# A change to a kernel

A Trainium2 kernel in Tile. Each change is traced through the code before it is run; then its result is given, and at the end why.

## The inputs

From the reference program:

~~~python
D_MODEL = 1024
BATCH = 1
SEQ = 1024
DEPTH = 2
GRID_W = 64
CTX_LEN = 256
N_MIXERS = 3
N_HEADS = 16
N_KV_HEADS = 4
HEAD_DIM = D_MODEL // N_HEADS
Q_PER_KV = N_HEADS // N_KV_HEADS
QKV_DIM = (N_HEADS + 2 * N_KV_HEADS) * HEAD_DIM
ATTN_SCALE = HEAD_DIM ** -0.5
ROPE_THETA = 10000.0
BLOCK_Q = 128
WINDOW = 128
NA_WIN_H = 8
NA_WIN_W = 16
N_GROUPS = 4
EXPERTS_PER_GROUP = 8
N_EXPERTS = N_GROUPS * EXPERTS_PER_GROUP
TOP_K_IN_GROUP = 2
EXPERT_HIDDEN = D_MODEL // 2
MOE_BLOCK = 128
NORM_EPS = 1e-6
NEG_INF = -1e30
N_A_LAYERS = (DEPTH + N_MIXERS - 1) // N_MIXERS
N_B_LAYERS = (DEPTH + N_MIXERS - 2) // N_MIXERS
N_C_LAYERS = DEPTH // N_MIXERS
kernel_name = 'hybrid_dit_window_dense_natten_hmoe'
_drawn_inputs = setup_inputs
def setup_inputs(seed: int = 0) -> dict:
    key = jax.random.key(seed)
    ks = jax.random.split(key, 24)
    def nrm(k, shape, s):
        return jax.random.normal(k, shape, jnp.float32) * s
    d, f, hd = D_MODEL, EXPERT_HIDDEN, N_HEADS * HEAD_DIM
    return {
        'x': nrm(ks[0], (BATCH, SEQ, d), 1.0),
        'c': nrm(ks[1], (BATCH, d), 1.0),
        'ctx': nrm(ks[2], (BATCH, CTX_LEN, d), 1.0),
        'c_ctx': nrm(ks[3], (d,), 1.0),
        'w_ada': nrm(ks[4], (DEPTH, d, 6 * d), 0.5 * d ** -0.5),
        'b_ada': nrm(ks[5], (DEPTH, 6 * d), 0.02),
        'g_attn': 1.0 + nrm(ks[6], (DEPTH, d), 0.05),
        'w_qkv': nrm(ks[7], (DEPTH, d, QKV_DIM), d ** -0.5),
        'w_o': nrm(ks[8], (DEPTH, hd, d), hd ** -0.5),
        'sink_a': nrm(ks[9], (N_A_LAYERS, N_HEADS), 1.0),
        'gq_b': 1.0 + nrm(ks[10], (N_B_LAYERS, HEAD_DIM), 0.05),
        'gk_b': 1.0 + nrm(ks[11], (N_B_LAYERS, HEAD_DIM), 0.05),
        'rpb_c': nrm(ks[12], (N_C_LAYERS, N_HEADS, 2 * NA_WIN_H - 1, 2 * NA_WIN_W - 1), 0.5),
        'g_ffn': 1.0 + nrm(ks[13], (DEPTH, d), 0.05),
        'w_group': nrm(ks[14], (DEPTH, d, N_GROUPS), d ** -0.5),
        'b_group': nrm(ks[15], (DEPTH, N_GROUPS), 0.01),
        'w_router': nrm(ks[16], (DEPTH, d, N_EXPERTS), d ** -0.5),
        'b_router': nrm(ks[17], (DEPTH, N_EXPERTS), 0.01),
        'w_gate': nrm(ks[18], (DEPTH, N_EXPERTS, d, f), d ** -0.5),
        'w_up': nrm(ks[19], (DEPTH, N_EXPERTS, d, f), d ** -0.5),
        'w_down': nrm(ks[20], (DEPTH, N_EXPERTS, f, d), f ** -0.5),
        'g_final': 1.0 + nrm(ks[21], (d,), 0.05),
    }
def setup_inputs(seed=0):
    import zlib
    import numpy as np
    out = dict(_drawn_inputs(seed))
    spreads = {}
    factors = {'g_attn': 6.578,
     'sink_a': 8.0,
     'gq_b': 8.0,
     'gk_b': 8.0,
     'b_group': 8.0,
     'b_router': 6.091}
    for name, (base, spread) in spreads.items():
        noise = np.random.default_rng([zlib.crc32(name.encode()), seed]).standard_normal(out[name].shape)
        drawn = base * np.exp(spread * noise) if base else spread * noise
        out[name] = __import__('jax').numpy.asarray(drawn.astype(out[name].dtype))
    for name, factor in factors.items():
        out[name] = (out[name] * factor).astype(out[name].dtype)
    return out
~~~

## The kernel

This version passes the check below. Parts that the changes do not touch are left out, as marked.

~~~python
from contextlib import ExitStack
import numpy as np
import concourse.bass as bass
import concourse.tile as tile
from concourse import mybir
from concourse.bass import ds
from concourse.masks import make_identity
F32 = mybir.dt.float32
F32R = mybir.dt.float32r
BF16 = mybir.dt.bfloat16
I32 = mybir.dt.int32
U32 = mybir.dt.uint32
# ... lines 13 to 17 left out
P = 128
D = 1024
KD = D // P
SEQ = 1024
CTX = 256
NLAT = SEQ // P
NCTX = CTX // P
NT = NLAT + NCTX
H = 16
KV = 4
HD = 64
# ... lines 29 to 34 left out
def rope_tables():
# ... lines 36 to 38 left out
    quarter = HD // 4
# ... lines 40 to 46 left out
def run(steps):
    while True:
        try:
            next(steps)
        except StopIteration as end:
            return end.value
def together(*many):
    many = list(many)
    while many:
        for g in list(many):
            try:
                next(g)
# ... lines 59 to 63 left out
    def tile(self, shape, dt, name, **kw):
        return self.tiles[name] if name in self.tiles else self.pool.tile(shape, dt, name=name, **kw)
class Kernel:
# ... lines 67 to 73 left out
    def pool(self, ctx, name, bufs=1, **kw):
        return ctx.enter_context(self.tc.tile_pool(name=name, bufs=bufs, reuse_waits="tile", **kw))
    def run(self):
        with ExitStack() as ctx:
            self.cp = self.pool(ctx, "consts")
            self.dram = self.pool(ctx, "scratch", space=DRAM)
            self.consts()
            self.mod = [self.scratch(f"mod{i}", [2, 6 * D], F32) for i in range(2)]
            self.x1 = [self.scratch(f"x1_{i}", [NT * P, D], F32) for i in range(2)]
            self.x2 = self.scratch("x2", [SEQ, D], F32)
            self.hf = [self.scratch(f"hf{i}", [NT * P, D], F32) for i in range(2)]
            self.y = [self.scratch(f"y{i}", [2 * NT * P, D], F32) for i in range(2)]
            self.lst = [self.scratch(f"lst{i}", [NT * P * NE, 4], I32) for i in range(2)]
            self.hT = [[self.scratch(f"hT{i}_{t}", [P, 2 * KD * P], F32) for t in range(NT)] for i in range(2)]
            self.qT = [[self.scratch(f"qT{i}_{t}", [P, 2, H * P], F32) for t in range(NT)] for i in range(2)]
            self.oT = [[self.scratch(f"oT{i}_{t}", [P, KD * P], F32) for t in range(NT)] for i in range(2)]
            for i in range(2):
                self.layer(i)
            self.final()
    def consts(self):
# ... lines 94 to 96 left out
        self.identR = cp.tile([P, P], F32R, name="identR")
        nc.vector.tensor_copy(self.identR, self.identF)
# ... lines 99 to 124 left out
        self.cos = cp.tile([P, NLAT, HD], F32, name="cos")
        nc.scalar.dma_start(self.cos, A["rope_cos"].rearrange("(t p) d -> p t d", p=P))
        self.sin = cp.tile([P, NLAT, HD], F32, name="sin")
# ... lines 128 to 146 left out
        self.sink = cp.tile([P, H], F32, name="sink")
        nc.scalar.dma_start(self.sink, bass.AP(tensor=sk.tensor, offset=sk.offset, ap=[[0, P], [1, H]]))
        self.sink3 = cp.tile([65, H], BF16, name="sink3")
        nc.vector.memset(self.sink3, 0.0)
        part = cp.tile([65, H], BF16, name="sinkp")
        for r in range(3):
            nc.vector.tensor_copy(part, self.sink[:65])
            nc.vector.tensor_copy(self.sink3[32 * r:32 * r + 1], part[32 * r:32 * r + 1])
            nc.vector.tensor_tensor(self.sink[:65], self.sink[:65], part, op=OP.subtract)
# ... lines 156 to 164 left out
    def ada_start(self):
        nc, tc, A = self.nc, self.tc, self.A
        with tc.tile_pool(name="c2p", bufs=1) as sb, tc.tile_pool(name="c2q", bufs=1, space=PSUM) as ps:
# ... lines 168 to 175 left out
    def ada_block(self, i, B, wp, sb, ps):
        nc, A = self.nc, self.A
        w_ada, b_ada = A["w_ada"], A["b_ada"]
        st = {}
        def step(k):
            if k == 0:
                st["pm"] = ps.tile([P, 512], F32, name="pm", bufs=1)
                st["b"] = sb.tile([P, 512], F32, name="bA", bufs=1)
                for g in range(4):
                    nc.sync.dma_start(st["b"][32 * g:32 * g + 2],
# ... lines 186 to 189 left out
            for g in range(4):
                nc.tensor.matmul(st["pm"][32 * g:32 * g + 2, :], lhsT=self.cT[:, k:2 * KD:KD],
                                 rhs=w[:, g * 512:(g + 1) * 512], start=(k == 0), stop=(k == KD - 1),
                                 tile_position=(0, 32 * g))
            if k == KD - 1:
                m = sb.tile([P, 512], F32, name="mA", bufs=1)
                for g in range(4):
                    r = slice(32 * g, 32 * g + 2)
                    nc.vector.tensor_tensor(m[r], st["pm"][r], st["b"][r], op=OP.add)
                    nc.sync.dma_start(self.mod[i][:, B * 2048 + g * 512:B * 2048 + (g + 1) * 512], m[r])
        return [lambda k=k: step(k) for k in range(KD)]
    def split(self, hi, lo, src):
        self.nc.scalar.activation(hi, src, AF.Copy)
        self.nc.vector.tensor_tensor(lo, src, hi.bitcast(F32), op=OP.subtract)
# ... lines 204 to 230 left out
    def head_rms(self, pool, q, nh, gb):
        nc = self.nc
        q3 = q.rearrange("p (h d) -> p h d", d=HD)
        sq = pool.tile([P, nh * HD], F32, name="sq", bufs=1)
        nc.scalar.activation(sq, q, AF.Square)
        yield
        ss = pool.tile([P, nh], F32, name="ssh")
        nc.vector.tensor_reduce(ss, sq.rearrange("p (h d) -> p h d", d=HD), axis=AX.X, op=OP.add)
        yield
        r = self.rstd(pool, ss, HD, nh, "rstdh")
        yield
        nc.vector.tensor_tensor(q3, q3, r[:, :, None].to_broadcast([P, nh, HD]), op=OP.mult)
        yield
        nc.gpsimd.tensor_tensor(q3, q3, gb[:, None, :].to_broadcast([P, nh, HD]), op=OP.mult)
    def rope(self, pool, q, t, nh, name):
        nc = self.nc
        r = pool.tile([P, nh * HD], F32, name=name)
        s = pool.tile([P, nh * HD], F32, name="sq", bufs=1)
        v = lambda a: a.rearrange("p (h d) -> p h d", d=HD)
        cb = self.cos[:, t, None, :].to_broadcast([P, nh, HD])
        nc.gpsimd.tensor_tensor(v(r), v(q), cb, op=OP.mult)
        w = lambda a, j: a.rearrange("p (h c j d) -> p h c j d", c=2, j=2, d=16)[:, :, :, j, :]
        for j in range(2):
            sb = self.sin[:, t, :].rearrange("p (c j d) -> p c j d", c=2, j=2)[:, None, :, j, :]
            nc.vector.tensor_tensor(w(s, j), w(q, 1 - j), sb.to_broadcast([P, nh, 2, 16]), op=OP.mult)
        yield
        nc.vector.tensor_tensor(r, r, s, op=OP.add)
        return r
    def layer(self, i):
        with ExitStack() as c3, ExitStack() as c4:
          with ExitStack() as ctx:
            kvp = self.pool(ctx, f"kv{i}")
            self.KT = kvp.tile([P, 2, KV, NT * P], F32R, name="KT")
            self.V = kvp.tile([P, NT, KV * HD], F32, name="V")
# ... lines 265 to 271 left out
            with ExitStack() as c2:
                self.wq = [None, None]
                half = lambda b: self.pool(c2, f"wq{i}_{b}").tile([P, 2, KD // 2, H * HD], F32R, name="wq")
# ... lines 275 to 290 left out
    def worow(self, i, c):
        src = self.A["w_o"][i].rearrange("(q s j d) n -> q s d j n", q=2, s=2, j=4, d=HD)
# ... lines 293 to 316 left out
    def combine(self, i, t, pool, gt):
# ... lines 318 to 322 left out
        yield
        nc.scalar.activation(y[:, 0, :], y[:, 0, :], AF.Copy, scale=self.wts[i][:, t, 0:1])
        yield
        nc.vector.scalar_tensor_tensor(y[:, 1, :], y[:, 1, :], self.wts[i][:, t, 1:2], y[:, 0, :],
                                       op0=OP.mult, op1=OP.add)
        yield
        nc.gpsimd.tensor_tensor(y[:, 1, :], y[:, 1, :], gt, op=OP.mult)
        yield
        nc.vector.tensor_tensor(x, x, y[:, 1, :], op=OP.add)
        return x
    def keys(self, i):
        nc, tc, A = self.nc, self.tc, self.A
        with ExitStack() as ctx:
            wp = self.pool(ctx, f"kw{i}", side="right")
            st = self.pool(ctx, f"kst{i}", 2, side="right")
# ... lines 338 to 341 left out
            if i:
                gk = self.bcast(wp, A["gk_b"][0], HD, "gk")
                gt = [self.bcast(wp, self.mod[0][v, 5 * D:6 * D], D, f"gt{v}") for v in range(2)]
            def load(t):
                v = int(t >= NLAT)
                if i == 0:
                    x = sb.tile([P, D], F32, name="x")
                    src = A["ctx"][0, (t - NLAT) * P:(t - NLAT + 1) * P, :] if v else A["x"][0, t * P:(t + 1) * P, :]
                    nc.sync.dma_start(x, src)
                else:
                    x = yield from self.combine(0, t, sb, gt[v])
# ... lines 353 to 355 left out
                yield
            def norm(t):
# ... lines 358 to 363 left out
                yield
                r = self.rstd(sb, ss, D, 1, "rstd")
                yield
                nc.vector.tensor_scalar(X[t], x, r, None, op0=OP.mult)
                yield
            def turn(t):
                v = int(t >= NLAT)
                x = X.pop(t)
# ... lines 372 to 376 left out
                yield
# ... lines 378 to 384 left out
                yield
                HL[t] = hl = sb.tile([P, 2, KD, P], F32R, name="hl")
                nc.scalar.activation(hl[:, 0], h, AF.Copy)
                yield
# ... lines 389 to 391 left out
                yield
            def product(t):
                hl = HL.pop(t)
                pk = ps.tile([P, 512], F32, name="pk")
                for k in range(KD):
                    self.mm3(pk, hl, w, k, slice(0, 512), k == 0, k == KD - 1)
                    if k % 2:
                        yield
                PK[t] = pk
            def post(t):
                v = int(t >= NLAT)
                pk = PK.pop(t)
                nc.scalar.activation(self.V[:, t, :], pk[:, KV * HD:], AF.Copy)
                kk = sb.tile([P, KV * HD], F32, name="kk")
                nc.scalar.activation(kk, pk[:, :KV * HD], AF.Copy)
                yield
                if i:
                    yield from self.head_rms(sb, kk, KV, gk)
                    yield
                if not v:
                    kk = yield from self.rope(sb, kk, t, KV, "kr")
                    yield
                k2 = sb.tile([P, 2, KV, 2, HD], F32R, name="k2")
                kb = kk.rearrange("p (h d) -> p h d", d=HD)[:, :, None, :].to_broadcast([P, KV, 2, HD])
                nc.vector.tensor_copy(k2[:, 0], kb)
                c = 1 if i else 2
                nc.vector.tensor_tensor(k2[:, 1, :, :c], kb[:, :, :c], k2[:, 0, :, :c].bitcast(F32), op=OP.subtract)
                if i:
                    nc.vector.tensor_copy(k2[:, 1, :, 1, :8], self.ones8[:, None, :].to_broadcast([P, KV, 8]))
                K2[t] = k2
                yield
            def turn_keys(t):
                k2 = K2.pop(t)
                pT = ps.tile([P, 2, KV, P], F32R, name="pT", bufs=1)
                for a in range(2):
                    m = 72 if a and i else P
                    for g in range(KV):
                        nc.tensor.transpose(pT[:m, a, g, :], k2[:, a, g].rearrange("p c d -> p (c d)")[:, :m], self.identR)
                    yield
                    nc.scalar.activation(self.KT[:m, a, :, t * P:(t + 1) * P], pT[:m, a].bitcast(F32), AF.Copy)
                yield
            if i == 0:
                run(load(0))
                run(load(1))
                run(norm(0))
                run(turn(0))
                w = self.load_split(wp, st, A["w_qkv"][i][:, H * HD:], 2 * KV * HD, "wkv")
                run(norm(1))
                run(turn(1))
                for t in range(NT):
                    if t + 2 < NT:
                        run(load(t + 2))
                    run(product(t))
                    if t + 2 < NT:
                        run(norm(t + 2))
                        run(turn(t + 2))
                    run(post(t))
                    run(turn_keys(t))
                    if 1 <= t <= KD:
                        self.load_wq(i, st, t - 1)
                return
            stages = ((turn, 1), (product, 0), (turn_keys, -2), (post, -1), (norm, 2), (load, 3))
            for t in range(-3, NT + 2):
                if t == -1:
                    w = self.load_split(wp, st, A["w_qkv"][i][:, H * HD:], 2 * KV * HD, "wkv")
                together(*[f(t + d) for f, d in stages if 0 <= t + d < NT])
                if 1 <= t <= 4:
                    self.load_wq(i, st, t - 1)
    def load_wq(self, i, stage, k, name="raw"):
        raw = stage.tile([P, H * HD], F32, name=name)
        self.nc.sync.dma_start(raw, self.A["w_qkv"][i][k * P:(k + 1) * P, :H * HD])
        w = self.wq[k // 4]
        self.split(w[:, 0, k % 4, :], w[:, 1, k % 4, :], raw)
    def queries(self, i):
        nc, tc, A = self.nc, self.tc, self.A
        nq = NT if i == 0 else NLAT
        with ExitStack() as ctx:
            wp = self.pool(ctx, f"qc{i}")
            sb = self.pool(ctx, f"qb{i}", 2)
            ps = self.pool(ctx, f"qp{i}", 2, space=PSUM)
            if i:
# ... lines 473 to 478 stand in the diff
            def load(t):
                HL[t] = sb.tile([P, 2, KD, P], F32R, name="hl")
                nc.sync.dma_start(HL[t].rearrange("p a k n -> p (a k n)").bitcast(F32), self.hT[i][t])
            def product(t):
                hl = HL.pop(t)
                PQ[t] = pq = ps.tile([P, D], F32, name="pq")
                for k in range(KD):
# ... lines 486 to 491 stand in the diff
                return q
# ... lines 493 to 503 stand in the diff
                    nc.tensor.matmul(S[:, :m], lhsT=self.first_q[rot][:, h, :], rhs=self.KT[:, 0, h // 4, c:c + m],
                                     start=True, stop=True)
                    nc.vector.tensor_reduce(tops[:, h, c // 512:c // 512 + 1], S[:, :m], axis=AX.X, op=OP.max, negate=True)
            if i:
                tops = wp.tile([P, 8, 3], F32, name="tops")
# ... lines 509 to 524 stand in the diff
                        qt = self.fqp.tile([P, 2, D], F32, name=f"fq{rot}")
# ... lines 526 to 532 stand in the diff
        nc = self.nc
        st = {}
        def norm():
            if i:
# ... lines 537 to 556 stand in the diff
            yield parts(rot)
            for b in range(0, H, nh):
                yield turn(rot, b)
    def attention(self, i):
        nc, tc = self.nc, self.tc
        nq = NT if i == 0 else NLAT
        G = 4 if i == 0 else 2
        width = 1024 if i == 0 else 1536
        with ExitStack() as ctx:
            sb = self.pool(ctx, f"ab{i}", 2)
            ps = self.pool(ctx, f"ap{i}", 2, space=PSUM)
            bg = []
            if i == 0:
                wada = self.pool(ctx, "adaw", 2)
                for a, B in ((0, 1), (0, 2), (1, 0), (1, 1), (1, 2)):
                    bg += self.ada_block(a, B, wada, sb, ps)
            order = [0, nq - 1] + list(range(1, nq - 1))
            units = [(t, 2 * pair + s, g0, j) for t in order for pair in range(2) for g0 in range(0, 4, G)
                     for s in range(2) for j in range(G)]
            QT, OT, PTS, PR, SOFT = {}, {}, {}, {}, {}
            def keytiles(t):
                if t >= NLAT:
                    return []
                return list(range(max(0, t - 1), min(NLAT, t + 2))) if i == 0 else list(range(NLAT))
            place = lambda rot: sb.tile([P, H, P], F32R, name=f"qt{rot}")
            def load(t):
                for rot in range(2 if t < NLAT else 1):
                    QT[t, rot] = place(rot)
                    nc.sync.dma_start(QT[t, rot].rearrange("p h n -> p (h n)").bitcast(F32), self.qT[i][t][:, rot, :])
            def scores(u):
                t, kv, g0, j = u
                h = kv * 4 + g0 + j
                kt = keytiles(t)
                nr = len(kt) * P
                nk = nr + CTX
                off = 512 - nr if i == 0 else 0
                st = {}
                def rot(c):
                    if c == 0:
                        st["S"] = ps.tile([P, width], F32, name="S")
                    S = st["S"]
                    k0 = kt[0] * P + c
                    n = min(512, nr - c)
                    if i == 0:
                        m0 = kt[0] - t + 1
                        nc.tensor.matmul(S[:, off:off + nr], lhsT=self.identB,
                                         rhs=self.mask[:, m0:m0 + len(kt), :].rearrange("p a n -> p (a n)"),
                                         start=True, stop=False)
                    for a in range(2):
                        nc.tensor.matmul(S[:, off + c:off + c + n], lhsT=QT[t, 1][:, h, :],
                                         rhs=self.KT[:, a, kv, k0:k0 + n], start=(a == 0 and i == 1), stop=(a == 1))
                def last():
                    if not nr:
                        st["S"] = ps.tile([P, width], F32, name="S")
                    S = st["S"]
                    for a in range(2):
                        nc.tensor.matmul(S[:, off + nr:off + nk], lhsT=QT[t, 0][:, h, :],
                                         rhs=self.KT[:, a, kv, SEQ:SEQ + CTX], start=(a == 0), stop=(a == 1))
                    if i == 0:
                        nc.tensor.matmul(S[:, off + nk:off + nk + 1], lhsT=self.onesB[:65, :],
                                         rhs=self.sink3[:, h:h + 1], start=True, stop=True)
                    S = S[:, off:off + nk + 1 - i]
                    s4 = sb.tile([P, 2], F32, name="s4", bufs=5)
                    st.update(S=S, nm=s4[:, 0:1], su=s4[:, 1:2])
                def top():
                    nc.vector.tensor_reduce(st["nm"], st["S"], axis=AX.X, op=OP.max, negate=True)
                def expo():
                    st["p"] = sb.tile([P, nk + 1 - i], F32, name="p", bufs=5)
                    nc.scalar.activation(st["p"], st["S"], AF.Exp, bias=st["nm"], accum_out=st["su"])
                def norm():
                    nc.vector.reciprocal(st["su"], st["su"])
                    nc.vector.tensor_scalar(st["p"][:, :nk], st["p"][:, :nk], st["su"], None, op0=OP.mult)
                    PR[u] = st["p"]
                SOFT[u] = (top, expo, norm)
                return [lambda c=c: rot(c) for c in range(0, nr, 512)] + [last]
            def transposes(u):
                t, kv, g0, j = u
                tiles = keytiles(t) + [NLAT, NLAT + 1]
                n = len(tiles)
                cuts = {2: [0, 2], 4: [0, 2, 4], 5: [0, 3, 5], 10: [0, 4, 8, 10]}[n]
# ... lines 637 to 640 left out
                p = PR.pop(u)
                PT = PTS[g, s]
                def part(a):
                    lo, hi = cuts[a], cuts[a + 1]
                    pT = ps.tile([P, 4, P], F32, name="pT", bufs=2 if i == 0 else 1)
                    for c in range(lo, hi):
                        nc.tensor.transpose(pT[:, c - lo, :], p[:, c * P:(c + 1) * P], self.identF)
                    out[a] = pT
                def evict(a):
                    lo, hi = cuts[a], cuts[a + 1]
                    dst = PT[:, lo:hi, j * P:(j + 1) * P]
                    if i and a == 1:
                        nc.vector.tensor_copy(dst, out[a][:, :hi - lo, :])
                    else:
                        nc.scalar.activation(dst, out[a][:, :hi - lo, :], AF.Copy)
# ... lines 656 to 658 left out
                return [(lambda a=a: part(a), lambda a=a: evict(a)) for a in range(len(cuts) - 1)]
            def values(g, tiles):
                t, pair, g0 = g
                st = {}
                def step(j):
                    if j == 0:
                        st["po"] = ps.tile([P, G * P], F32, name="po", bufs=1)
                    po = st["po"]
                    for s in range(2):
                        kv = 2 * pair + s
                        nc.tensor.matmul(po[64 * s:64 * s + 64, :],
                                         lhsT=self.V[:, tiles[j], kv * HD:(kv + 1) * HD],
# ... lines 671 to 677 left out
                    if c + G == KD:
                        nc.sync.dma_start(self.oT[i][t], OT.pop(t).rearrange("p c n -> p (c n)"))
# ... lines 680 to 686 left out
            given = Given(sb, {"q2": two[0].rearrange("p a n -> p (a n)").bitcast(F32R)
                               .rearrange("p (h a d) -> p h a d", h=H, a=2),
                               "sq": two[1][:, 0, :], "qr": two[1][:, 1, :]})
            turning = self.query_steps(i, nq - 1, self.last_q, given, place,
                                       lambda: ps.tile([P, 4, P], F32, name="pT", bufs=2 if i == 0 else 1).bitcast(F32R),
                                       4, lambda rot, qt: QT.update({(nq - 1, rot): qt}))
            SK = 3
            TURN = {3: 1, 4: 1, 6: 2, 7: 2, 8: 1, 11: 2, 12: 2}
            for n in range(len(units) + SK):
                sp = scores(units[n]) if n < len(units) else []
                tp = transposes(units[n - SK]) if n >= SK else []
                for _ in range(TURN.get(n, 0)):
                    run(next(turning, iter(())))
                if n < len(units) and n and n % H == 0 and n // H + 1 < nq:
                    load(order[n // H + 1])
                take = -(-len(pending) // (2 * G - (n - SK) % (2 * G)))
                pv = [pending.pop(0) for _ in range(min(take, len(pending)))]
                if bg and n % 3 == 1:
                    bg.pop(0)()
# ... lines 706 to 708 left out
                for a in range(na):
# ... lines 710 to 715 left out
                    if a == 0 and 2 <= n <= len(units) + 1:
                        SOFT.pop(units[n - 2])[2]()
# ... lines 718 to 731 left out
    def dense(self, i):
        nc, tc = self.nc, self.tc
        with ExitStack() as ctx:
# ... lines 735 to 737 left out
            order = [0, 1, NLAT - 1] + list(range(2, NLAT - 1))
# ... lines 739 to 746 left out
            place = lambda rot: sb.tile([P, H, P], F32R, name=f"qt{rot}")
            def load(t):
                for rot in range(2):
                    QT[t, rot] = place(rot)
                    nc.sync.dma_start(QT[t, rot].rearrange("p h n -> p (h n)").bitcast(F32), self.qT[i][t][:, rot, :])
            def again(n):
                t, pair = pairs[n]
                QS[n] = sb.tile([72, 2, 8, P], F32R, name="qs")
                for rot in range(2):
                    src = QT[t, rot][:64, 8 * pair:8 * pair + 8, :]
                    if n == 0 and rot:
                        nc.scalar.activation(QS[n][:64, rot], src.bitcast(F32), AF.Copy)
                    else:
                        nc.sync.dma_start(QS[n][:64, rot].bitcast(F32), src.bitcast(F32))
            def natural(n, h):
                t, pair = pairs[n]
                kv = 2 * pair + h // 4
                S = ps.tile([P, SEQ + CTX], F32, name="S")
                for c, m, rot in ((0, 512, 1), (512, 512, 1), (SEQ, CTX, 0)):
                    nc.tensor.matmul(S[:, c:c + m], lhsT=QT[t, rot][:, 8 * pair + h, :],
                                     rhs=self.KT[:, 0, kv, c:c + m], start=True, stop=True)
                if h == 0:
                    MX[n] = sb.tile([P, 8], F32, name="mx")
                return lambda: nc.vector.tensor_reduce(MX[n][:, h:h + 1], S, axis=AX.X, op=OP.max, negate=True)
            def scores(n, j):
                t, pair = pairs[n]
                rot = int(j < NLAT)
                b = ps.tile([P, 2, 512], F32, name="T", bufs=2)
                for s in range(2):
                    kv, c = 2 * pair + s, slice(j * P, (j + 1) * P)
                    q = QT[t, rot][:, 8 * pair + 4 * s:8 * pair + 4 * s + 4, :].rearrange("p h q -> p (h q)")
                    nc.tensor.matmul(b[:, s], lhsT=self.KT[:, 0, kv, c], rhs=q, start=True, stop=False)
                    q = QS[n][:, rot, 4 * s:4 * s + 4, :].rearrange("p h q -> p (h q)")
# ... lines 780 to 782 left out
            def values(n, j):
                if j == 0:
                    PO[n] = ps.tile([P, 512], F32, name="po")
                for s in range(2):
                    kv = 2 * pairs[n][1] + s
                    nc.tensor.matmul(PO[n][64 * s:64 * s + 64, :], lhsT=self.V[:, j, kv * HD:(kv + 1) * HD],
# ... lines 789 to 809 left out
            def out(n):
# ... lines 811 to 814 left out
                nc.scalar.activation(OT[t][:, 4 * pair:4 * pair + 4, :], PO.pop(n).rearrange("p (g q) -> p g q", g=4),
                                     AF.Copy)
            def total(n, b):
# ... lines 818 to 820 left out
                if n < len(pairs) - 1:
                    nc.scalar.activation(SUM[n], b[:, :512], AF.Copy)
# ... lines 823 to 826 left out
            def divide(n):
                t, pair = pairs[n]
                o = OT[t][:, 4 * pair:4 * pair + 4, :]
                nc.vector.tensor_tensor(o, o, SUM.pop(n).rearrange("p (g q) -> p g q", g=4), op=OP.mult)
                if pair:
                    nc.sync.dma_start(self.oT[i][t], OT.pop(t).rearrange("p c n -> p (c n)"))
            QT[0, 0], QT[0, 1] = self.first_q
            spare = [self.wop.tile([P, 2, D], F32, name=f"fq{j}") for j in range(2)]
            given = Given(sb, {"q2": spare[0].rearrange("p a n -> p (a n)").bitcast(F32R)
                               .rearrange("p (h a d) -> p h a d", h=H, a=2),
# ... lines 837 to 839 left out
            turning = self.query_steps(i, NLAT - 1, self.last_q, given, place,
                                       lambda: ps.tile([P, 4, P], F32, name="T", bufs=2).bitcast(F32R),
                                       4, lambda rot, qt: QT.update({(NLAT - 1, rot): qt}))
            turning = (None for steps in turning for _ in steps)
# ... lines 844 to 849 left out
            for n in range(N + 1):
                if n >= 4 and n % 2 == 0 and n // 2 + 1 < NLAT:
                    load(order[n // 2 + 1])
                for j in range(NT if n < N else 1):
# ... lines 854 to 858 left out
                    if n + 1 < N:
                        if j < 8:
                            after.append(natural(n + 1, j))
# ... lines 862 to 884 left out
                    if n < 3:
                        next(turning, None)
# ... lines 887 to 892 left out
    def project(self, i):
        nc, tc, A = self.nc, self.tc, self.A
        nt = NT if i == 0 else NLAT
        nv = 2 if i == 0 else 1
        with ExitStack() as ctx:
# ... lines 898 to 901 left out
            def load(t):
                v = int(t >= NLAT)
# ... lines 904 to 908 left out
                else:
                    src = A["ctx"][0, (t - NLAT) * P:(t - NLAT + 1) * P, :] if v else A["x"][0, t * P:(t + 1) * P, :]
# ... lines 911 to 913 left out
            def product(t):
                ol = O.pop(t)
                PO[t] = po = ps.tile([P, D], F32, name="po")
                for k in range(KD):
                    for n in range(2):
                        s = slice(n * 512, (n + 1) * 512)
                        self.mm3(po[:, s], ol, wo, k, s, k == 0, k == KD - 1)
            def post(t):
                v = int(t >= NLAT)
                x = X.pop(t)
                g = sb.tile([P, D], F32, name="g")
                nc.vector.tensor_tensor(g, PO.pop(t), gta[v], op=OP.mult)
                nc.vector.tensor_tensor(x, x, g, op=OP.add)
                nc.sync.dma_start(self.x1[i][t * P:(t + 1) * P, :], x)
                r = self.row_rstd(sb, x)
                hh = sb.tile([P, D], F32, name="hh")
                nc.vector.scalar_tensor_tensor(hh, x, r, gf[v], op0=OP.mult, op1=OP.mult)
                nc.gpsimd.tensor_tensor(hh, hh, shf[v], op=OP.add)
                nc.sync.dma_start(self.hf[i][t * P:(t + 1) * P, :], hh)
                pt = ps.tile([P, KD, P], F32, name="pt", bufs=1)
                for k in range(KD):
                    nc.tensor.transpose(pt[:, k, :], hh[:, k * P:(k + 1) * P], self.identF)
                hT = sb.tile([P, KD, P], F32, name="hT")
                nc.scalar.activation(hT[:, :4], pt[:, :4], AF.Copy)
                nc.vector.tensor_copy(hT[:, 4:], pt[:, 4:])
                pr = ps.tile([P, P], F32, name="pl", bufs=1)
                for k in range(KD):
                    nc.tensor.matmul(pr[:40, :], lhsT=wr[:, k, :], rhs=hT[:, k, :], start=(k == 0), stop=(k == KD - 1))
                lt = sb.tile([40, P], F32, name="lt")
                nc.vector.tensor_copy(lt, pr[:40, :])
                pl = ps.tile([P, 40], F32, name="pl", bufs=1)
                nc.tensor.transpose(pl, lt, self.identF[:40, :40])
                self.route(i, t, sb, ps, pl, br, macc, dl, plist, V, late, t == nt - 1)
# ... lines 947 to 968 left out
            late = wp.tile([P, nt, 2, 32], BF16, name="late")
# ... lines 970 to 973 left out
            for t in range(nt):
                product(t)
# ... lines 976 to 979 left out
                if t:
                    post(t - 1)
            post(nt - 1)
# ... lines 983 to 997 left out
    def route(self, i, t, sb, ps, pl, br, macc, dl, plist, V, late, last):
# ... lines 999 to 1035 left out
        for k in range(2):
# ... lines 1037 to 1039 left out
            nc.vector.tensor_scalar(late[:, t, k], self.slots[:, P:], rk[:, k:k + 1], None, op0=OP.is_equal)
            nc.tensor.matmul(plist[:, 0, :], lhsT=R[:, k], rhs=V[:, t, k].rearrange("p c e -> p (c e)"),
                             start=(t == 0 and k == 0), stop=(last and k == 1))
        if last:
            self.lists(sb, plist, 0, self.list0)
            for b in range(2 * t + 2):
                for g in range(4):
                    nc.tensor.matmul(plist[32 * g:32 * g + 32, 1, :], lhsT=late[:, b // 2, b % 2],
# ... lines 1048 to 1080 left out
    def moe(self, i):
        nc, tc, A = self.nc, self.tc, self.A
        nt = NT if i == 0 else NLAT
        AHEAD = 4
        raw = self.raw
        with ExitStack() as ctx:
# ... lines 1087 to 1145 left out
            def product(out, x, w, cols, first, last):
                nc.tensor.matmul(out, lhsT=x[:, 0], rhs=w[:, 0, cols], start=first, stop=False)
                nc.tensor.matmul(out, lhsT=x[:, 0], rhs=w[:, 1, cols], start=False, stop=False)
                nc.tensor.matmul(out, lhsT=x[:, 1], rhs=w[:, 0, cols], start=False, stop=last)
            def gate_up(e, c, halves=(0, 1)):
                a, r = divmod(c, 4)
                w = hl[e, c].rearrange("p a (k n) -> p a k n", n=HID)
                for b in halves if a else (0,):
# ... lines 1154 to 1156 left out
                    for k in range(2):
                        kk = 2 * r + k
                        product(pg[e, a, b], xT[e][:, :, kk], w[:, :, k], slice(b * n, b * n + n), kk == 0, kk == KD - 1)
# ... lines 1160 to 1164 left out
            def further(e, idx):
# ... lines 1166 to 1188 left out
                nc.scalar.activation(yo, py, AF.Copy)
# ... lines 1190 to 1239 left out
            for e in range(NE):
# ... lines 1241 to 1259 left out
                nc.scalar.activation(hT[:, 0, :2], ph[:, :2], AF.Copy)
# ... lines 1261 to 1265 left out
                nc.scalar.activation(hT[:, 0, 2:], ph[:, 2:], AF.Copy)
# ... lines 1267 to 1269 left out
                py = ps.tile([P, D], F32, name="py")
                for k in range(4):
                    for n in range(2):
                        cols = slice(n * 512, (n + 1) * 512)
                        product(py[:, cols], hT[:, :, k], hl[e, 8 + k], cols, k == 0, k == 3)
# ... lines 1275 to 1277 left out
                nc.scalar.activation(yo, py, AF.Copy)
                scatter(yo, list0[:, 1, e:e + 1])
                ahead()
    def final(self):
        nc, tc, A = self.nc, self.tc, self.A
        with tc.tile_pool(name="fw", bufs=1) as wp, tc.tile_pool(name="fb", bufs=3) as sb:
            gt = self.bcast(wp, self.mod[1][0, 5 * D:6 * D], D, "gt")
            gf = self.bcast(wp, A["g_final"], D, "gf")
            for t in range(NLAT):
                x = run(self.combine(1, t, sb, gt))
# ... lines 1288 to 1292 left out
def kernel(**inputs):
# ... lines 1294 to 1302 left out
    with tile.TileContext(nc) as tc:
        Kernel(tc, aps, out).run()
    r = _run(nc, [arrays], core_ids=[0])
    return r.results[0]["out_0"]
~~~

## The check

Each version is built for the chip and then run in the instruction-level simulator with its race detector on. The run must end, and the outputs must be finite and agree with the reference within bounds. A version can fail by a data race, a semaphore race, a deadlock, NaN or inf, wrong values, a read of memory that it has not written, or a refusal by the build. The simulator fills memory that was never written with NaN and refuses most reads of bytes that still belong to an earlier tile. Tile gives a tile its slot at its first write; tiles of one tag take their slots in the order in which the code first writes them, while other ready work may be reordered; a deadlock over slots is found when the kernel is built.

## Change 1, to the kernel above

~~~diff
--- before.py
+++ after.py
@@ -473,6 +473,7 @@
                 self.gq = self.bcast(self.qp, A["gq_b"][0], HD, "gq")
                 nc.vector.tensor_scalar(self.gq, self.gq, HD ** -0.5, None, op0=OP.mult)
             HL, PQ = {}, {}
+            heads = list(range(8))
             if i:
                 for k in range(4, KD):
                     self.load_wq(i, sb, k, "qr")
@@ -486,6 +487,7 @@
                     for n in range(2):
                         s = slice(n * 512, (n + 1) * 512)
                         self.mm3(pq[:, s], hl, self.wq[k // 4], k, s, k == 0, k == KD - 1, k % 4)
+                    yield
             def copy(t):
                 q = self.qp.tile([P, D], F32, name="q")
                 nc.scalar.activation(q, PQ.pop(t), AF.Copy, scale=1.0 if i else HD ** -0.5)
@@ -493,11 +495,13 @@
             def post(t):
                 def turned(rot, qt):
                     nc.sync.dma_start(self.qT[i][t][:, rot, :], qt.rearrange("p h n -> p (h n)").bitcast(F32))
-                nh = 4 if i else H // 2
                 place = lambda rot: sb.tile([P, H, P], F32R, name="qt")
-                part = lambda: ps.tile([P, nh, P], F32R, name="pT")
-                for steps in self.query_steps(i, t, copy(t), sb, place, part, nh, turned):
-                    run(steps)
+                part = lambda: ps.tile([P, 4, P], F32R, name="pT", bufs=2 if i else 4)
+                steps = list(self.query_steps(i, t, copy(t), sb, place, part, 4, turned))
+                before = (0, 1, 6) if t < NLAT else (0, 1)
+                for k in before:
+                    run(steps[k])
+                return [f for k, f in enumerate(steps) if k not in before]
             def natural(h):
                 for c, m, rot in ((0, 512, 1), (512, 512, 1), (SEQ, CTX, 0)):
                     S = ps.tile([P, 512], F32, name="S")
@@ -509,16 +513,23 @@
                 self.first_top = self.qp.tile([P, 8], F32, name="top")
             load(0)
             load(1)
+            turns = []
             for t in range(nq):
-                product(t)
+                late = turns
+                if t:
+                    turns = post(t - 1)
+                for k, _ in enumerate(product(t)):
+                    if k >= 4:
+                        late = late + turns[:1]
+                        del turns[:1]
+                    if late:
+                        run(late.pop(0))
+                    if i and t >= 2 and k in (2, 6) and len(heads):
+                        natural(heads.pop(0))
+                for f in late:
+                    run(f)
                 if t + 2 < nq:
                     load(t + 2)
-                if t:
-                    post(t - 1)
-                if i and t >= 2:
-                    for h in range(8):
-                        if 2 + h * (nq - 2) // 8 == t:
-                            natural(h)
                 if t == (1 if i else nq - 1):
                     self.first_q = []
                     for rot in range(2):
@@ -526,7 +537,11 @@
                         qt = qt.rearrange("p a n -> p (a n)").bitcast(F32R)
                         nc.sync.dma_start(qt.bitcast(F32), self.qT[i][0][:, rot, :])
                         self.first_q.append(qt.rearrange("p (h n) -> p h n", h=H))
+            for f in turns:
+                run(f)
             if i:
+                for h in heads:
+                    natural(h)
                 nc.vector.tensor_reduce(self.first_top, tops, axis=AX.X, op=OP.min)
             self.last_q = copy(nq - 1)
     def query_steps(self, i, t, q, pool, place, part, nh, then):
@@ -537,20 +552,22 @@
                 yield from self.head_rms(pool, q, H, self.gq)
         def parts(rot):
             src = (yield from self.rope(pool, q, t, H, "qr")) if rot else q
-            st["q2"] = pool.tile([P, H, 2, HD], F32R, name="q2", bufs=2)
-            hi, lo = st["q2"][:, :, 0, :], st["q2"][:, :, 1, :]
+            q2 = pool.tile([P, H, 2, HD], F32R, name="q2", bufs=2)
+            hi, lo = q2[:, :, 0, :], q2[:, :, 1, :]
             src = src.rearrange("p (h d) -> p h d", d=HD)
             nc.vector.tensor_copy(hi, src)
             yield
             nc.vector.tensor_tensor(lo, src, hi.bitcast(F32), op=OP.subtract)
-            st["qt"] = place(rot)
+            st[rot] = q2, place(rot)
+            yield
         def turn(rot, b):
             pT = part()
+            q2, qt = st[rot]
             for j in range(nh):
-                nc.tensor.transpose(pT[:, j, :], st["q2"][:, b + j].rearrange("p a d -> p (a d)"), self.identR)
-            nc.scalar.activation(st["qt"][:, b:b + nh, :], pT.bitcast(F32), AF.Copy)
+                nc.tensor.transpose(pT[:, j, :], q2[:, b + j].rearrange("p a d -> p (a d)"), self.identR)
+            nc.scalar.activation(qt[:, b:b + nh, :], pT.bitcast(F32), AF.Copy)
             if b + nh == H:
-                then(rot, st["qt"])
+                then(rot, qt)
             yield
         yield norm()
         for rot in range(2 if t < NLAT else 1):
~~~

### Trace

1. The diff, in order.
 - `heads = list(range(8))`: a Python list.
 - `product` gains a `yield` per `k`, so eight per call.
 - `post`: `pT` becomes `[P, 4, P]`, with 2 bufs when `i` and 4 otherwise. The steps are listed, numbers 0, 1 and 6 (or 0, 1) run at once, and the rest are returned.
 - Main loop: `post(t - 1)` now precedes `product(t)`. The returned turns are spread over the `k` trips of this iteration and the next, and `natural` is called at `k in (2, 6)`.
 - The block filling `self.first_q` keeps its place and condition.
 - After the loop, leftover turns and heads are run.
 - `query_steps`: `st[rot]` holds a `q2` and a `qt` per rotation, and `parts` gains a final `yield`.

2. PSUM banks. `pq` is `[P, 1024]` F32, which is 4 KiB or 2 banks; with 2 bufs it takes 4.
 - For `i == 0`, `pT` is 512 words or 1 bank; 4 bufs take 4, for a total of 8.
 - For `i == 1`, `pT` takes 2 and `S` (`[P, 512]`, pool default 2) takes 2, for a total of 8.
 The Trainium skill gives 8 banks per partition, so `queries`' own pool fits. No SBUF tag grows: `q2` was already `bufs=2`, and `qt` keeps its shape and pool.

3. Step numbering. `query_steps` yields `norm`, `parts(0)`, the turns for b=0,4,8,12, `parts(1)`, then four more turns. The indices are 0, 1, 2-5, 6, 7-10, so `before = (0, 1, 6)` selects `norm` and both `parts`. For t >= NLAT there are six steps, and (0, 1) is right. Each is a generator that does not start until `run`, so `list(...)` emits nothing. `post` returns eight turns for a latent tile: four of rotation 0, then four of rotation 1.

4. Are `q2` and `qt` bound correctly when both `parts` run before any turn? The old single `st["q2"]` would have been overwritten. `st[rot] = q2, place(rot)` with `q2, qt = st[rot]` keeps them apart. The users with `Given` hand out one shared `q2`, but `attention` and `dense` consume steps in order, so rotation 0's turns are emitted before `parts(1)` writes it.

5. Do the `q2` slots deadlock? At t=2, `post(1)` emits `parts(0)` and `parts(1)`. The second writes the slot of `q2` (tile 0, rotation 1), whose turns are coded later, at k=0..3. That write waits for those transposes.
 The transposes need only an already written `q2`, a `pT` slot freed by ScalarE, and a `qt` slot freed by a store. `natural` at k=2 uses three `S` tiles over two slots, so its third needs a VectorE reduction coded after the waiting copy. That reduction is ready independently of the copy, and ready work may be reordered past it. No cycle of true dependencies appears.

6. `dense` consumes one `yield` per `next(turning, None)`, up to `NT` = 10 per n for n < 3, so 30. It needs norm 4, `parts(0)` 2, turns 8 and `parts(1)` 3, which is 17. Tile `NLAT - 1` is third in `order`, so its scores begin at n=4 and its `natural` calls at n=3. The extra yields are absorbed. In `attention`, TURN sums to 11 while context tile 9 has 6 steps, so that also completes.

7. The loop by hand for `i == 1`.
 - t=0: `late = turns = []`, and nothing is run.
 - t=1: `late = []`, `turns = post(0)`, eight entries. At k=0..3 `late` is empty. At k=4, 5, 6, 7 one entry moves and `run(late.pop(0))` runs it. These four are rotation 0's turns with b=0,4,8,12. The last meets `b + nh == H` and calls `then`, storing `self.qT[1][0][:, 0, :]`.
 - The closing `for f in late` finds nothing. `turns` still holds rotation 1's four turns.

8. Who has written `qT[1][0][:, 1, :]` by the end of t=1? The same iteration goes on to `if t == (1 if i else nq - 1):`, true at t=1 when `i` is 1. It emits, for both rotations, `nc.sync.dma_start(qt.bitcast(F32), self.qT[i][0][:, rot, :])`. For rot=1 the source's writer is `turned(1, qt)`, called only by the turn with b=12 of rotation 1. That turn is in `turns`, becomes `late` at t=2, and runs at k=3 there.
 So the load is traced before its only store. Dependencies follow code order: the later store becomes a write after a read, and nothing makes the load wait for the data. The removed order had `post(0)` finish both rotations before this block.

9. Could those bytes have another writer? `self.qT` makes a separate scratch `qT{i}_{t}` per layer and tile, so layer 0's stores went to `qT0_0`. The printed stores into this tensor are `turned`'s alone. Half of `qT1_0`, the rotation 1 half, is therefore unwritten at the load. The body of `scratch` is left out, but it has no reason to fill a destination that is fully stored later.

10. Layer 0 has the same block at t = 9. Tile 0's rotation 1 turns ran at t=2, so that load is ordered after its store. The fault exists only in layer 1.

11. Remaining places. `natural` starts at t=2, after `first_q` exists in Python, and reads `self.first_q[1]`, the bad copy. Twelve call slots (t=2..7, two each) cover eight heads. For `i == 1` the last turns, from `post(6)`, run after the loop before `self.last_q = copy(nq - 1)`. For `i == 0`, `post(8)` leaves four turns, all run at k=4..7 of t=9. These are sound.

12. Weighing. Slots, banks and step counts hold. The certain fault is the load of `qT1_0` rotation 1 at t=1, before any store to it on every schedule. It brings in never-written scratch, which the simulator fills with NaN. That read precedes any NaN in scores or outputs, so the forecast is a failure as a read of unwritten memory, with NaN as the alternative label.

Verdict before the run: it reads memory that it has not written, or goes out of bounds (chance of passing: 4 in 100).

### Result

The version produced NaN or inf.

~~~text
NonfiniteError: qT1_0_179 has 262144 nan elements, 100%
~~~

## Trying a fix

Step 8 names this fault: the load into `self.first_q` at t=1 precedes rotation 1's store. The message fits it: `qT1_0` is layer 1, tile 0, and 262144 = 128 x 16 x 128 elements is one rotation's slice, entirely NaN. `natural` must follow the delayed load.

~~~diff
--- before.py
+++ after.py
@@ -525,5 +525,5 @@
                     if late:
                         run(late.pop(0))
-                    if i and t >= 2 and k in (2, 6) and len(heads):
+                    if i and t >= 3 and k in (2, 6) and len(heads):
                         natural(heads.pop(0))
                 for f in late:
@@ -531,5 +531,5 @@
                 if t + 2 < nq:
                     load(t + 2)
-                if t == (1 if i else nq - 1):
+                if t == (2 if i else nq - 1):
                     self.first_q = []
                     for rot in range(2):
~~~

At t=2 the last rotation 1 turn of tile 0 runs at k=3, so the load after that loop follows both stores. `natural` now begins at t=3, after `first_q` exists; t=3 to 6 offer eight places for eight heads. No tile, slot or bank is added. The build already accepted the spread turns. What remains is a slot order changed by the later load, or a numerical or race fault that the NaN hid. Chance of passing: 88 in 100.

The patched version passed the check.

The run confirms that with the load at t=2 and `natural` from t=3 the check passes; the patched version was not run on a chip. It cures the order fault and keeps the spread turns. It gives up the two `natural` calls at t=2; the eight heads now fill t=3 to 6. Both lines ran together, so neither is proven alone.

## Why change 1 failed

Dependencies follow code order: a load coded before the store of its bytes never waits for that store; the store waits for the load instead. Before the change, `post(0)` ran every step at t=1, so both halves were stored ahead of the block that fills `self.first_q`.

A chip would be harmed: by the code, the load takes stale HBM bytes, which feed `natural` and, through `QT[0, 0], QT[0, 1] = self.first_q`, the dense scores.

The trace in hindsight. The forecast had the right cause; the check reported it as NaN, the alternative label of step 12. Steps 7 and 8 decided it. Recounts agree: 8 banks, 17 yields against 30, TURN sum 11, twelve `natural` slots for eight heads. Step 9 guessed about `scratch`, whose body is left out; a half that was wholly NaN shows that nothing had filled it. Step 5 reasoned about scheduling over `q2`; the failing version got past the build, so no deadlock over slots was found there, and the patched version passed with the same spread turns. Step 10's clearing of layer 0 holds too: the patched version leaves that load at t = 9.

To carry over. When the tail of a step is deferred into a later loop trip, list every load of what that tail stores, and check that each load still comes, in code order, after the stores of the bytes that it reads, for every layer's trip number.
